# A change to a kernel

A Trainium2 kernel in Tile. Each change is traced through the code before it is run; then its result is given, and at the end why.

## The inputs

From the reference program:

~~~python
D_MODEL = 1024
BATCH = 1
SEQ = 512
DEPTH = 1
N_META = 16
D_FF = 2816
RET_HEADS = 4
RET_DK = 256
RET_DV = 512
RET_CHUNK = 128
ATT_HEADS = 8
ATT_DH = 128
IDX_HEADS = 8
IDX_DH = 64
TOPK_MAX = 256
DSA_QBLOCK = 32
ROPE_THETA = 10000.0
EPS = 1e-6
RET_QK = RET_HEADS * RET_DK
RET_V = RET_HEADS * RET_DV
ATT_W = ATT_HEADS * ATT_DH
IDX_Q = IDX_HEADS * IDX_DH
IN_SPLITS = (RET_QK, RET_QK, RET_V, RET_V, ATT_W, ATT_W, ATT_W, IDX_Q, IDX_DH, IDX_HEADS, D_MODEL, D_MODEL)
D_IN = sum(IN_SPLITS)
kernel_name = 'hybrid_retention_dsa_macaron'
_drawn_inputs = setup_inputs
def setup_inputs(seed: int = 0) -> dict:
    key = jax.random.key(seed)
    ks = jax.random.split(key, 16)
    f32 = jnp.float32
    def dense(k, fan_in, fan_out):
        return jax.random.normal(k, (DEPTH, fan_in, fan_out), f32) * fan_in ** -0.5
    def gain(k, shape):
        return 1.0 + 0.02 * jax.random.normal(k, shape, f32)
    return {
        'x': jax.random.normal(ks[0], (BATCH, SEQ, D_MODEL), f32),
        'meta_tokens': jax.random.normal(ks[1], (N_META, D_MODEL), f32),
        'ffn1_norm': gain(ks[2], (DEPTH, D_MODEL)),
        'ffn1_w_gate': dense(ks[3], D_MODEL, D_FF),
        'ffn1_w_up': dense(ks[4], D_MODEL, D_FF),
        'ffn1_w_down': dense(ks[5], D_FF, D_MODEL),
        'mix_norm': gain(ks[6], (DEPTH, D_MODEL)),
        'w_in': dense(ks[7], D_MODEL, D_IN),
        'w_ret_out': dense(ks[8], RET_V, D_MODEL),
        'w_att_out': dense(ks[9], ATT_W, D_MODEL),
        'w_mix_out': dense(ks[10], D_MODEL, D_MODEL),
        'ffn2_norm': gain(ks[11], (DEPTH, D_MODEL)),
        'ffn2_w_gate': dense(ks[12], D_MODEL, D_FF),
        'ffn2_w_up': dense(ks[13], D_MODEL, D_FF),
        'ffn2_w_down': dense(ks[14], D_FF, D_MODEL),
        'final_norm': gain(ks[15], (D_MODEL,)),
    }
def setup_inputs(seed=0):
    import zlib
    import numpy as np
    out = dict(_drawn_inputs(seed))
    spreads = {}
    factors = {'ffn1_norm': 5.001, 'mix_norm': 3.563, 'ffn2_norm': 7.467, 'final_norm': 2.86}
    for name, (base, spread) in spreads.items():
        noise = np.random.default_rng([zlib.crc32(name.encode()), seed]).standard_normal(out[name].shape)
        drawn = base * np.exp(spread * noise) if base else spread * noise
        out[name] = __import__('jax').numpy.asarray(drawn.astype(out[name].dtype))
    for name, factor in factors.items():
        out[name] = (out[name] * factor).astype(out[name].dtype)
    return out
~~~

## The kernel

This version passes the check below. Parts that the changes do not touch are left out, as marked.

~~~python
import math
from contextlib import ExitStack
import numpy as np
import concourse.bass as bass
import concourse.tile as tile
from concourse import mybir
from concourse.masks import make_identity
from concourse._compat import with_exitstack
F32 = mybir.dt.float32
F32R = mybir.dt.float32r
AF = mybir.ActivationFunctionType
ALU = mybir.AluOpType
PSUM = bass.MemoryType.PSUM
DRAM = bass.MemoryType.DRAM
P = 128
D = 1024
KD = D // P
S = 512
NM = 16
T = S + NM
TX = 576
WPAD = 64
TH = T // 2
XO = 48
FF = 2816
NF = FF // P
# ... lines 27 to 68 left out
def kernel_body(ctx: ExitStack, tc: tile.TileContext, x, meta, g1, wg1, wu1, wd1, gm,
                      w_in, w_ro, w_ao, w_mo, g2, wg2, wu2, wd2, gf, rope, decay, causal, out):
# ... lines 71 to 73 left out
    wg1, wu1, wd1, w_in = wg1[0], wu1[0], wd1[0], w_in[0]
    w_ro, w_ao, w_mo = w_ro[0], w_ao[0], w_mo[0]
    wg2, wu2, wd2 = wg2[0], wu2[0], wd2[0]
    ctx.enter_context(tc.manual_schedule(engines={mybir.EngineType.PE}))
    def pool(name, bufs=1, space=None, side=None):
        kw = {} if space is None else {"space": space}
        if side is not None:
            kw["side"] = side
        return tc.tile_pool(name=name, bufs=bufs, reuse_waits="tile", **kw)
    cpool = ctx.enter_context(tc.tile_pool(name="cpool", bufs=1))
    xpool = ctx.enter_context(tc.tile_pool(name="xpool", bufs=1))
    wpool = ctx.enter_context(tc.tile_pool(name="wpool", bufs=2))
    dpool = ctx.enter_context(tc.tile_pool(name="dpool", bufs=1, space=DRAM))
# ... lines 87 to 95 left out
    def split(src, hi, lo, eng=nc.vector):
        nc.scalar.activation(hi, src, AF.Copy)
        eng.tensor_tensor(lo, src, hi.bitcast(F32), ALU.subtract)
    def split_gain(src, gain, hi, lo):
        ins = nc.scalar.activation(hi, src, AF.Identity, scale=gain)
        nc.vector.scalar_tensor_tensor(lo, src, gain, hi.bitcast(F32), ALU.mult, ALU.subtract)
        return ins
    w_at = [8]
    def load_w(src, nk, n):
        raw = wpool.tile([P, 2048], F32, tag="raw", name="raw", bufs=2)
        v = raw[:, : nk * n].rearrange("p (k c) -> p k c", k=nk)
        nc.sync.dma_start(v, src.rearrange("(k p) c -> p k c", p=P))
        return v
    def split_w(v, eng=nc.vector):
        nk, n = v.shape[1], v.shape[2]
        hi = wpool.tile([P, 1024 + WPAD], F32R, tag="whi", name="whi", bufs=3)[:, w_at[0] :]
        lo = wpool.tile([P, 1024 + WPAD], F32R, tag="wlo", name="wlo", bufs=3)[:, w_at[0] :]
        hv = hi[:, : nk * n].rearrange("p (k c) -> p k c", k=nk)
        lv = lo[:, : nk * n].rearrange("p (k c) -> p k c", k=nk)
        split(v, hv, lv, eng)
        return hv, lv
    def mm3(outs, w, xs, nk, first=True, last=True, onto=False, between=()):
        wh, wl = w
        for k in range(nk):
# ... lines 120 to 123 left out
            for i, (a, b) in enumerate(((wh, xh), (wh, xl), (wl, xh))):
                for o, sl in outs:
                    nc.tensor.matmul(o, a[:, k, :], b[:, sl], start=first and k == 0 and i == 0,
                                     stop=last and k == nk - 1 and i == 2, skip_group_check=onto)
    class Cols:
        def __init__(self, src, c0, n, nk=KD, step=2):
            self.src, self.c0, self.n, self.nk, self.step = src, c0, n, nk, step
# ... lines 131 to 133 left out
        def next(self):
# ... lines 135 to 137 left out
            if j == 0:
                n = min(self.step, self.n - i) * P
                c = self.c0 + i * P
                self.raw = load_w(self.src[: self.nk * P, c : c + n], self.nk, n)
# ... lines 142 to 168 left out
    def rstd_of(col, n, dim, dst, sp, psum, tail):
# ... lines 170 to 172 left out
        r = sp.tile([P, 5], F32, tag="rcol", name="rcol", bufs=2)
        nc.gpsimd.tensor_tensor(r[:, :nb], ms[:, :nb], mhalf[:, :nb], ALU.pow)
        yield True
        yield True
        diag, hi, lo = (tmp() for _ in range(3))
        hi, lo = hi.bitcast(F32R), lo.bitcast(F32R)
        nc.vector.tensor_tensor(diag[:, :S].rearrange("p (b c) -> p b c", b=4),
                                ident.unsqueeze(1).to_broadcast([P, 4, P]),
                                r[:, :4].unsqueeze(2).to_broadcast([P, 4, P]), ALU.mult)
        if n > S:
            nc.vector.tensor_scalar(diag[:, S:n], ident[:, tail : tail + n - S], r[:, 4:5], None, ALU.mult)
        split(diag[:, :n], hi[:, :n], lo[:, :n])
        ps = psum()
        for c0 in range(0, n, S):
            cs = slice(c0, min(c0 + S, n))
            for i, part in enumerate((hi, lo)):
                nc.tensor.matmul(ps[:, cs], ones_r, part[:, cs], start=i == 0, stop=i == 1)
        nc.scalar.activation(dst, ps[:, :n], AF.Copy)
        yield False
    def wide(n):
        return -(-n // 64) * 64
    def add_square(h, ssum, first, tpool, n=T, bufs=2, eng=nc.gpsimd):
        if first:
            nc.scalar.activation(ssum[:, :n], h, AF.Square)
        else:
            sq = tpool.tile([P, wide(n)], F32, tag="sq", name="sq", bufs=bufs)
            nc.scalar.activation(sq[:, :n], h, AF.Square)
            eng.tensor_tensor(ssum[:, :n], ssum[:, :n], sq[:, :n], ALU.add)
    R = cpool.tile([P, T], F32, name="R", tag="R", bufs=2)
    late = {}
    ssum2 = cpool.tile([P, T], F32, name="ssum2", tag="ssum2")
    hd = dpool.tile([KD, P, S], F32, name="hd")
    vst = dpool.tile([6, P, 4, 4, P], F32, name="vst")
    vd = dpool.tile([6, 2, P, P], F32, name="vd")
    fq = dpool.tile([P, 4, S], F32, name="fq")
# ... lines 208 to 220 stand in the diff
        nc.gpsimd.memset(p.tile([P, n], F32, tag=f"gap{n}", name="gap"), 0.0)
    gap(cpool, 8)
    xlast = cpool.tile([P, KD, 32], F32, name="xlast")
    nc.gpsimd.memset(xlast, 0.0)
    def in_two(src, hi, lo):
        nc.scalar.activation(hi, src, AF.Copy)
        return lambda: nc.vector.tensor_tensor(lo, src, hi.bitcast(F32), ALU.subtract)
    def in_two_by_dma(src, hi, lo):
        nc.scalar.activation(hi, src, AF.Copy)
        nc.scalar.activation(lo, src, AF.Copy, scale=-1.0)
        return lambda: nc.gpsimd.dma_start(lo, src, accum_op=ALU.add)
    BUSY = {mybir.EngineType.PE, mybir.EngineType.Activation, mybir.EngineType.DVE}
    def steps_through(steps, ahead=None):
        ws = {}
        def pre(i):
            if i < len(steps):
                steps[i][0]()
        def upper(i):
            if i < len(steps):
                v = steps[i][1]()
                if isinstance(v, tuple):
                    ws[i] = v
                    return
                n, c = v.shape[1:]
                at = (*steps[i], w_at[0])[3]
                hi, lo = (wpool.tile([P, 1024 + WPAD], F32R, tag=t, name=t, bufs=3)[:, at : at + n * c]
                          .rearrange("p (k c) -> p k c", k=n) for t in ("whi", "wlo"))
                ws[i] = (hi, lo, (in_two, in_two_by_dma)[len(steps[i]) > 4](v, hi, lo))
        def lower(i):
            if i < len(steps):
                ws[i][2]()
        for i in range(4):
            pre(i)
        for i in range(2):
# ... lines 255 to 259 left out
        while i < len(steps):
            while begun <= i + (ahead or [4])[0]:
# ... lines 262 to 264 left out
            steps[i][2](ws.pop(i)[:2], lambda: lower(i + 2))
            yield
            i += 1
    class Sevens:
        def __init__(self, n, width, wg, wu):
            self.n, self.th, self.width, self.wg, self.wu = n, n // 2, width, wg, wu
            self.one, self.two = slice(0, n // 2), slice(n // 2, n)
# ... lines 272 to 281 left out
        spill = {}
# ... lines 283 to 287 left out
        def hidden(self, f, src, which=(0, 1)):
            hid = self.hid
            if f not in hid:
                h, l = (self.hidp.tile([P, 2, self.width], F32R, tag=f"h{c}{f // 2 % 3}", name=f"h{c}")[:, :, : self.n]
# ... lines 292 to 295 left out
            return in_two(src, *(hid[f, 2] if len(which) == 2 else hid[f + which[0]]))
        def spare(self, c, name):
            return self.hidp.tile([P, 2, self.width], F32, tag=f"h{c}2", name=name)[:, :, : self.n]
# ... lines 299 to 303 left out
        def quarter(self, r, c):
            return self.xn[r - 1][:, :, (self.one, self.two)[c - 1]]
# ... lines 306 to 320 left out
        def split_x(self, ks, sl):
            for k in ks:
                split(self.xn[k // 4][:, k % 4, sl], *(t[:, sl] for t in xs(k)))
        def moving(self, name):
# ... lines 325 to 327 left out
            k0, sl = {"B11": (0, self.one), "B21": (4, self.one), "B22": (4, self.two)}[name]
# ... lines 329 to 388 left out
        def pair_steps(self, f, soon):
            d, th = {}, self.th
            def take_gate(i, ps, other):
# ... lines 392 to 394 left out
                if other is not None:
# ... lines 396 to 398 left out
                elif i == 2:
                    self.behind.append(lambda: nc.scalar.activation(st[:, 2], ps[:, :th], AF.Silu))
                elif i == 3:
                    nc.scalar.activation(st[:, 3], g[:, 3], AF.Silu)
            def take_up(i, ps, other):
# ... lines 404 to 407 left out
                if other is not None:
# ... lines 409 to 414 left out
                elif soon:
                    nc.vector.tensor_tensor(u[:, 2], ps[:, :th], st[:, 2], ALU.mult)
                    self.hidden(f, tiles[:, 1], (1,))()
                else:
                    nc.scalar.activation(u[:, 2], ps[:, :th], AF.Copy)
                    nc.vector.tensor_tensor(u, u, st, ALU.mult)
                    if f in self.spill:
                        self.spill[f](u)
# ... lines 423 to 432 left out
    fp = f1s.enter_context(pool("f1"))
    later = ExitStack()
    if True:
# ... lines 436 to 471 left out
        def load_first(raw, i, ks):
            src = wg1[:, i * P : (i + 1) * P].rearrange("(k p) c -> p k c", p=P)
            nc.sync.dma_start(raw[:, ks], src[:, ks])
        first_raw = [wpool.tile([P, 2048], F32, tag="raw", name="raw", bufs=2)[:, : KD * P]
                     .rearrange("p (k c) -> p k c", k=KD) for _ in range(2)]
        lo, hi = slice(0, 4), slice(4, 8)
        for cs, ks in zip(half, (lo, hi)):
            for b in range(2):
                load_x(b, cs)
            load_first(first_raw[0], 0, ks)
# ... lines 482 to 488 left out
        def turned(h, ks):
# ... lines 490 to 492 left out
            for i, k in enumerate(ks):
# ... lines 494 to 496 left out
            return ps, hs, w, ks
        def taken(t, i):
            ps, hs, w, ks = t
            xh, xl = xs(ks[i])
            split_gain(ps[:, i * w : (i + 1) * w], gains[:, 0, ks[i] : ks[i] + 1], xh[:, hs], xl[:, hs])
        def kept(t, on_act):
            ps, hs, w, ks = t
            n = len(ks)
            k = slice(ks[0] % 4, ks[-1] % 4 + 1, 2) if n > 1 else slice(ks[0] % 4, ks[0] % 4 + 1)
            dst = hT4[ks[0] // 4][:, k, hs]
# ... lines 507 to 511 left out
        def new_w():
            return [wpool.tile([P, 1024 + WPAD], F32R, tag=n, name=n, bufs=3)[:, w_at[0] : w_at[0] + 1024]
                    .rearrange("p (k c) -> p k c", k=KD) for n in ("whi", "wlo")]
        def gate_part(i, h, ks, which=(0, 1, 2)):
            o, sl = halves(pss[i], CUT0)[0][h]
            w = first_ws[i]
            for k in ks:
                xh, xl = xs(k)
                for j in which:
# ... lines 521 to 530 left out
        with tc.manual_schedule(engines={mybir.EngineType.PE, mybir.EngineType.Activation, mybir.EngineType.DVE}):
# ... lines 532 to 538 left out
            def weights(i, ks):
                split(first_raw[i][:, ks], first_ws[i][0][:, ks], first_ws[i][1][:, ks])
# ... lines 541 to 543 left out
            weights(0, lo)
# ... lines 545 to 553 left out
            weights(0, hi)
# ... lines 555 to 617 left out
        hidp = hids.enter_context(pool("hid"))
        s1 = Sevens(T, TX, wg1, wu1)
        s1.hidp = hidp
        s1.token_sums(ttp)
        one, two = s1.one, s1.two
# ... lines 623 to 629 left out
        with tc.manual_schedule(engines=BUSY):
# ... lines 631 to 647 left out
            s1.sums = s1.rooms = wss.enter_context(pool("ws", 1, side="right"))
# ... lines 649 to 675 left out
        def down(f0, nf, taken_by, order=range(KD), load=load_w):
            raws = {}
            steps = []
            for c in order:
                def pre(c=c):
                    if c % 2 == 0:
                        raws[c] = load(wd1[f0 * P : (f0 + nf) * P, c * P : (c + 2) * P], nf, 2 * P)
                def src(c=c):
                    return raws[c // 2 * 2][:, :, c % 2 * P : (c % 2 + 1) * P]
                def run(w, lower, c=c):
                    ps = [s1.bank("psd")[:, :TH] for _ in range(2)]
                    mm3([(ps[0], one), (ps[1], two)], w, lambda k: s1.hid[f0 + k], nf)
                    lower()
                    s1.catch_up()
                    for p_, sl in zip(ps, (one, two)):
                        nc.vector.scalar_tensor_tensor(hT[c][:, sl], p_, 0.5, hT[c][:, sl], ALU.mult, ALU.add)
                    taken_by(c)
                    s1.next_sum4()
                steps.append((pre, src, run))
            return steps
# ... lines 696 to 698 left out
        def finish(c, half):
            sl = (one, two)[half]
            h, gain, begins = hT[c][:, sl], gains[:, 1, c : c + 1], c == 4 * half
            d = {}
            def upper():
                if (c < 4) == (half == 0):
                    new_x(c, XO)
                xh, total = xs(c)[0][:, sl], late["s"][:, sl]
# ... lines 707 to 710 left out
            def lower():
                xh, xl = (t[:, sl] for t in xs(c))
                total = late["s"][:, sl]
# ... lines 714 to 719 left out
        def turn(tags):
            tags.append(tags.pop(0))
            return tags[-1]
        room_tags, part_tags, raw_tags = ["hh2", "hl2"], ["hh0", "hl0", "hh2", "hl2"], ["R", "ssum2", "R"]
        def one_row(tag):
            return cpool.tile([P, T], F32, tag=tag, name="hraw", bufs=2 if tag == "R" else 1)
        def spill1(f, u):
            k = (f - F0) // 2
            all4 = hidp.tile([P, 2, TX], F32, tag=turn(room_tags), name="ts")[:, :, :T].rearrange("p a (b t) -> p a b t", b=2)
# ... lines 729 to 735 left out
        blocks = {}
# ... lines 737 to 740 left out
        def bring_two(k):
            total, other = one_row("R")[:, :S], one_row("ssum2")[:, :S]
            for t in (total, other):
                in_order(t, wrows1[0][:, k, C2])
            pool_order(total, wrows1[1][:, k, C2], accum_op=ALU.add)
            return [total, other]
        def bring_first(k):
            t = hidp.tile([P, S], F32, tag="wq", name="wq")
            pool_order(t, wrows1[0][:, k, C1])
            return [t]
        def sums1(k):
            total, other, first = blocks["now"]
# ... lines 753 to 757 left out
        def bring_next(k):
            blocks["now"] = bring_two(k + 1)
            pool_order(wx1[3, :, k + 1, :], wrows1[1][:, k + 1, C1])
        def next_first(k):
            if k:
                blocks["now"] += bring_first(k)
        def nothing(k):
            pass
        s1.spill = {f: (lambda u, f=f: s1.behind.append(lambda: spill1(f, u))) for f in range(F0, F1, 2)}
        s1.extra = [lambda k=k, do=do: do(k) for k in range(8) for do in (next_first, nothing, sums1, bring_next)][:31]
        unit, ahead, streams = {}, [4], {}
        def load_row(src, nk, n):
            v = unit["p"].tile([P, T], F32, tag="xr", name="raw", bufs=6)[:, : nk * n].rearrange("p (k c) -> p k c", k=nk)
# ... lines 771 to 776 left out
        def product1(tag, src, which, pool_of, taken, onto=None):
            steps, ws = [], []
            for j in range(4):
                d = {}
                def pre(j=j, d=d, ws=ws):
                    if j % 2 == 0:
                        t = unit["p"].tile([P, 2048], F32, tag="wr", name="raw", bufs=2) if (tag, j) in SPARE_W else \
                            wpool.tile([P, 2048], F32, tag="raw", name="raw", bufs=2)
                        ws.append(t.rearrange("p (k c) -> p k c", k=4))
                    d["w"] = ws[j // 2][:, j % 2 * 2 : j % 2 * 2 + 2]
                    in_order(d["w"], src[:, 2 * j : 2 * j + 2, :])
                    first = tag == "X" or (tag == "Z" and j < 2)
                    d["x"] = one_row(turn(raw_tags)) if first else unit["p"].tile([P, T], F32, tag="xr", name="raw", bufs=6)
                    in_order(d["x"].rearrange("p (k t) -> p k t", k=2), hx1[which, :, 2 * j : 2 * j + 2, :])
                def upper(d=d):
                    hi, lo = (wpool.tile([P, 1024 + WPAD], F32R, tag=t, name=t, bufs=3)[:, w_at[0] :][:, : 2 * S]
                              .rearrange("p (k c) -> p k c", k=2) for t in ("whi", "wlo"))
                    lower_w = in_two(d["w"], hi, lo)
                    xp = hidp.tile([P, 2, TX], F32R, tag=turn(part_tags), name="xp")[:, :, :T]
                    lower_x = in_two(d["x"], xp[:, 0], xp[:, 1])
                    d["xp"] = xp.rearrange("p a (k t) -> p a k t", k=2)
                    return hi, lo, lambda: (lower_w(), lower_x())
                def run(w, lower, j=j, d=d):
                    if j == 0 and onto is None:
                        streams[tag] = [unit[pool_of].tile([P, S], F32, tag="bank", name=f"ps{tag}")[:, :TH] for _ in range(4)]
                    if (tag, j) == ("Q", 0):
                        ahead[0] = 4
                    pss = streams[onto or tag]
                    h, l = (d["xp"][:, i] for i in range(2))
                    first, last = j == 0 and onto is None, j == 3
                    parts = [finish(*i) for i in FINISHED.get((tag, j), ())]
                    begun = 2 - len(parts)
                    for c in range(4):
                        for k in range(2):
                            for i, (a, m) in enumerate(((w[0], h), (w[0], l), (w[1], h))):
                                nc.tensor.matmul(pss[c], a[:, k, c * P : (c + 1) * P], m[:, k, :],
                                                 start=first and k == 0 and i == 0, stop=last and k == 1 and i == 2,
                                                 skip_group_check=onto is not None)
                        if c == 0:
                            lower()
                        if last:
# ... lines 818 to 826 left out
        def added1(*to):
            def taken(c, ps):
                for half, right in to:
                    h = hT[4 * right + c][:, (one, two)[half]]
                    nc.vector.scalar_tensor_tensor(h, ps, 0.5, h, ALU.mult, ALU.add)
            return taken
        def begin_sums(c):
            if c == 0:
                late["R"] = cpool.tile([P, T], F32, name="R2", tag="R", bufs=2)
                late["s"] = cpool.tile([P, T], F32, name="ssum2", tag="ssum2")
# ... lines 837 to 845 left out
        steps = down(0, 4, keep_sums)
        for f in range(F0, NF, 2):
            steps += s1.pair_steps(f, False)
        n_busy = len(steps)
        steps += product1("X", wrows1[0][:, :, C1], 0, "A", added1((0, 0)))
        steps += product1("Z", wrows1[1][:, :, C1], 2, "B", added1((0, 0)))
        steps += down(F1, 2, begin_sums, load=load_row)
# ... lines 853 to 856 left out
        steps += product1("Q", wrows1[1][:, :, C2], 7, "A", last_taken)
        dv = {}
        first, second = slice(0, 2 * P), slice(2 * P, 4 * P)
        def enter_mixer():
# ... lines 861 to 867 left out
            dv["norm"] = rstd_steps(late["s"], T, D, late["R"], fp, lambda: mm_tile("psn"))
# ... lines 869 to 879 left out
        def normed_out(i):
            ps, r = early_ps[i], late["R"][:, early[i][1]]
# ... lines 882 to 892 left out
        def with_norm(ks):
            for k in ks:
                nc.vector.scalar_tensor_tensor(hT[k], hT[k], gains[:, 1, k : k + 1], late["R"], ALU.mult, ALU.mult)
# ... lines 896 to 905 left out
        def split_xn(ks, sl):
            for k in ks:
                split(hT[k][:, sl], *(t[:, sl] for t in xs(k)))
        def early_step(i):
# ... lines 910 to 914 left out
            def run(w, lower):
# ... lines 916 to 919 left out
                elif i == 4:
# ... lines 921 to 998 left out
        class Values:
# ... lines 1000 to 1009 left out
            def sums(self, n, j):
# ... lines 1011 to 1017 left out
                elif n == 3:
# ... lines 1019 to 1049 left out
            def steps(self, nxt, beside):
# ... lines 1051 to 1053 left out
                def step(i):
                    n, name, bank_ = self.PRODUCTS[i // 2]
                    j, onto = i % 2 * 2, i // 2 in (2, 4, 5, 6)
# ... lines 1057 to 1059 left out
                    def run(w, lower):
# ... lines 1061 to 1066 left out
                        for t in range(2):
                            for k in range(2):
                                xh, xl = self.tokens(name, j + k, t)
                                for m, (a, b) in enumerate(((xh, w[0]), (xl, w[0]), (xh, w[1]))):
                                    nc.tensor.matmul(d[bank_][t], a, b[:, k, :], start=not onto and j + k + m == 0,
                                                     stop=j + k == 3 and m == 2, skip_group_check=onto)
# ... lines 1073 to 1118 left out
        blocks["now"] = bring_two(0) + bring_first(0)
        pool_order(wx1[3, :, 0, :], wrows1[1][:, 0, C1])
        pipe = steps_through(steps, ahead)
        with tc.manual_schedule(engines=BUSY):
# ... lines 1123 to 1151 left out
            s1.split_x(range(4, 8), two)
# ... lines 1153 to 1158 left out
            ahead[0] = 6
            bankst.close()
            for name in "AB":
                unit[name] = bankst.enter_context(pool(f"f1{name}", 4, PSUM))
# ... lines 1163 to 1165 left out
    w_at[0] = 0
# ... lines 1167 to 1172 left out
    def rope_swap(ps, cos, sin, half, n, eng=nc.gpsimd):
        a, b = tmp(), tmp()
        av, bv = a[:, :n], b[:, :n]
        for r in range(0, P, 2 * half):
            lo, hi = slice(r, r + half), slice(r + half, r + 2 * half)
            nc.scalar.activation(bv[hi], ps[lo], AF.Copy)
            nc.scalar.activation(bv[lo], ps[hi], AF.Copy)
# ... lines 1180 to 1183 left out
    def index_steps():
# ... lines 1185 to 1189 left out
        for j in (3, 2, 1):
            n = P * (j + 1)
            for h0 in range(0, IH, 2):
# ... lines 1193 to 1195 left out
                for i, (a, b) in enumerate(((qh, ikh), (qh, ikl), (ql, ikh))):
                    for ps, r in zip(pair, (0, 64)):
                        nc.tensor.matmul(ps[:, :n], a[r : r + 64, qs], b[r : r + 64, :n], start=i == 0, stop=i == 2)
                rels = [tmp() for _ in pair]
                for rel, ps in zip(rels, pair):
# ... lines 1201 to 1225 left out
        src = vst[i].rearrange("p c b d -> p c (b d)")
# ... lines 1227 to 1264 left out
    if True:
# ... lines 1266 to 1295 left out
        def index_keys(i):
# ... lines 1297 to 1300 left out
            elif i == 1:
# ... lines 1302 to 1344 left out
        def decayed(h):
# ... lines 1346 to 1348 left out
            for kb in range(5):
# ... lines 1350 to 1352 left out
                ks = slice(kb * P, kb * P + kn)
                for k in range(2):
                    for i, (a, b) in enumerate(((rk[k][0], rq[k][0]), (rk[k][0], rq[k][1]), (rk[k][1], rq[k][0]))):
                        nc.tensor.matmul(ps[:kn, :n], a[:, ks], b[:, KQ[kb] :],
# ... lines 1357 to 1405 left out
        def norm_diag(h):
            d = heads[h]
            diag = tmp()[:, :S]
            d["diag"] = hi, lo = [tmp()[:, :S].bitcast(F32R) for _ in range(2)]
            TT(diag.rearrange("p (b c) -> p b c", b=4), ident.unsqueeze(1).to_broadcast([P, 4, P]),
               d["rcol"][:, :4].unsqueeze(2).to_broadcast([P, 4, P]), ALU.mult)
            return in_two(diag, hi, lo)
# ... lines 1413 to 1432 left out
        def tiles(key, src, c0, n, nk=KD, width=P):
            def one(i):
                def pre():
                    if i % 2 == 0:
                        m = min(2, n - i) * width
                        raws[key, i] = load_w(src[: nk * P, c0 + i * width : c0 + i * width + m], nk, m)
# ... lines 1439 to 1446 left out
        def proj(name, sl, between, behind):
            def run(w, lower):
                if sl is None:
# ... lines 1450 to 1457 left out
        def steps_of(tiles_, runs, *how):
            return [(*t, r, 0, *how) for t, r in zip(tiles_, runs)]
        THREE = ((2, pair), (4, pair), (7, pair))
        def gates_of(h):
# ... lines 1462 to 1468 left out
            def behind_1(ps):
# ... lines 1470 to 1473 left out
                elif h > 1:
                    two_normed_parts(p, 0)
            def behind_2(ps):
# ... lines 1477 to 1479 left out
                elif h > 1:
                    two_normed_parts(p, 2)
            def behind_3(ps):
# ... lines 1483 to 1487 left out
                    picks["steps"] = select_steps()
                elif h == 1:
# ... lines 1490 to 1501 left out
            elif h:
                some_picks = (3, lambda: pick(1))
                inside = [(sums,), (spread,), (some_picks,), (some_picks,)]
            runs = [proj("psrg", REAL, i, b) for i, b in zip(inside, (behind_0, behind_1, behind_2, behind_3))]
# ... lines 1506 to 1699 left out
    def bring_blocks(k):
        ts = []
        for tag, (half, cs) in zip(("R", "R", "ssum2", "score3"), BLOCKS):
            ts.append(block_room(tag))
            tc.keep_in_program_order(nc.sync.dma_start(ts[-1], wrows[half][:, k, cs]))
        return ts
    def block_sums(k, *ts):
        for i, (to, x, y, op) in enumerate(BLOCK_SUMS):
            tc.keep_in_program_order(nc.vector.tensor_tensor(ts[to], ts[x], ts[y], op))
            nc.sync.dma_start(wx[i, :, k, :], ts[to])
    def out_tile(ps):
        w = ao_cols.next()
        mm3([(ps, slice(0, S))], w, lambda k: ao_parts[k], KD - 1, onto=True)
# ... lines 1713 to 1716 left out
    with pool("ao") as ao:
        vo = [ao.tile([P, AH, S], F32R, tag=f"vo{i}", name="vo") for i in range(2)]
        ao_parts = [(vo[0][:, c, :], vo[1][:, c, :]) for c in range(AH)]
        with pool("at") as at:
# ... lines 1721 to 1811 left out
            for h in range(AH):
                more = h + 1 < AH
                scores(q, k)
                if h > 1:
                    block_sums(h - 2, *blocks)
                    blocks = bring_blocks(h - 1)
# ... lines 1818 to 1834 left out
                if h == 1:
                    blocks = bring_blocks(0)
# ... lines 1837 to 1842 left out
        mgp = mgs.enter_context(pool("mgp", 1, side="right"))
        mg = []
        with pool("ou") as ou:
            tp.update(pool=ou, bufs=3)
            sa = []
            for c in range(2):
                t = ou.tile([P, S], F32, tag="gate", name="gate", bufs=1)
                nc.scalar.dma_start(t, gd[c])
                gate_acc(c, t)
            n_left = ga.at
            while ga.at < ga.n:
                sa.append(gate_a(sm_tile("psga")))
            psats = [out_tile_ends(*a) for a in psats]
            for c in range(KD):
                if c < len(psats):
                    ps = psats[c]
                else:
                    w = ao_cols.next()
                    ps = sm_tile("psat")
                    mm3([(ps, slice(0, S))], w, lambda k: ao_parts[k], KD)
                if c < n_left:
                    t = ou.tile([P, S], F32, tag="sa", name="sa", bufs=3)
                    nc.scalar.dma_start(t, gd[KD + c])
                else:
                    t = sa[c - n_left]
                nc.vector.scalar_tensor_tensor(t, t, 1.0, ps, ALU.add, ALU.mult)
                if c in doubled:
                    nc.vector.tensor_tensor(t, t, acc_r[c], ALU.add)
                else:
                    nc.vector.scalar_tensor_tensor(t, t, 0.5, acc_r[c], ALU.mult, ALU.add)
                mh = mgp.tile([P, S], F32R, tag=f"mh{c}", name="mh")
                ml = mgp.tile([P, S], F32R, tag=f"ml{c}", name="ml")
                if c in doubled:
                    nc.scalar.activation(mh, t, AF.Copy, scale=0.5)
                    nc.vector.scalar_tensor_tensor(ml, t, 0.5, mh.bitcast(F32), ALU.mult, ALU.subtract)
# ... lines 1878 to 1887 stand in the diff
    hTok = [hpool.tile([P, D], F32, tag=f"hTok{b}", name=f"hTok{b}") for b in range(4)]
    ssum3 = hpool.tile([P, S], F32, tag="ssum3", name="ssum3")
    R3 = hpool.tile([P, S], F32, tag="R3", name="R3")
    s2 = Sevens(S, S, wg2, wu2)
    s2.sums = ctx.enter_context(pool("sums2", 1))
    with pool("om") as ou:
        tp.update(pool=ou, bufs=3)
        def to_tokens(c, hc):
            ps = sm_tile("psht")
            for b in range(4):
                nc.tensor.transpose(ps[:, b * P : (b + 1) * P], hc[:, b * P : (b + 1) * P], ident)
            for b in range(4):
                nc.scalar.activation(hTok[b][:, c * P : (c + 1) * P], ps[:, b * P : (b + 1) * P], AF.Copy)
        cols = Cols(w_mo, 0, KD)
        pend = None
        for c in range(KD):
            hc = ou.tile([P, S], F32, tag="hc", name="hc", bufs=4)
            nc.scalar.dma_start(hc, hd[c])
            w = cols.next()
            ps = sm_tile("psmo")
            mm3([(ps, slice(0, S))], w, lambda k: mg[k], KD)
            if pend:
                to_tokens(*pend)
            nc.vector.tensor_tensor(hc, ps, hc, ALU.add)
            h, l = new_x(c)
            if c % 4 == 0:
                s2.new_scaled()
            xc = s2.xn[c // 4][:, c % 4, :]
            nc.scalar.activation(xc, hc, AF.Identity, scale=gains[:, 2, c : c + 1])
            split(xc, h[:, :S], l[:, :S])
            add_square(hc, ssum3, c == 0, ou, S)
            pend = (c, hc)
        last_tokens = lambda a=pend: to_tokens(*a)
        RS = slice(0, S)
        norm = rstd_steps(ssum3, S, D, R3, ou, lambda: sm_tile("psn"))
# ... lines 1923 to 1937 left out
    R = R3
    mixps.close()
    with pool("hid2") as hidp, ExitStack() as later:
        s2.hidp, s2.banks = hidp, later.enter_context(pool("f2ps", 8, PSUM))
        s2.token_sums(later.enter_context(pool("tt2")))
        s2.rooms = later.enter_context(pool("rooms2"))
        one, two = s2.one, s2.two
# ... lines 1945 to 1980 left out
        def products(ps, b, k, w, j, first, last, onto=False):
            h, l = s2.hid[k]
            bs = slice(b * P, (b + 1) * P)
            for i, (a, m) in enumerate(((h, w[0]), (h, w[1]), (l, w[0]))):
                nc.tensor.matmul(ps, a[:, bs], m[:, j, :], start=first and i == 0, stop=last and i == 2,
                                 skip_group_check=onto)
        def down(f0, nf, n, taken_by):
            d = {}
            steps = []
            for at in range(n):
                c, k0 = divmod(at * 2, nf)
                def pre(at=at, c=c, k0=k0):
                    if at % 2 == 0:
                        d["raw"] = wpool.tile([P, 2048], F32, tag="raw", name="raw", bufs=2).rearrange("p (k c) -> p k c", k=4)
                    d[at] = d["raw"][:, at % 2 * 2 : at % 2 * 2 + 2]
                    rows = slice((f0 + k0) * P, (f0 + k0 + 2) * P)
                    nc.sync.dma_start(d[at], wd2[rows, c * S : (c + 1) * S].rearrange("(k p) c -> p k c", p=P))
                def run(w, lower, c=c, k0=k0):
                    if k0 == 0:
                        d["ps"] = [s2.bank("psd") for _ in range(4)]
                    for b in range(4):
                        for k in range(k0, k0 + 2):
                            products(d["ps"][b], b, f0 + k, w, k - k0, k == 0, k == nf - 1)
                        if b == 1:
                            lower()
                            s2.catch_up()
                    if k0 == nf - 2:
                        for b in range(4):
                            add_sums(b, slice(c * S, (c + 1) * S), d["ps"][b])
                            taken_by(b, c)
                    s2.next_sum4()
                steps.append((pre, lambda at=at: d[at], run))
            return steps, d
        def keep(b, c):
            pass
        fin = {}
        def square_sum(b, i, cs):
            junk = fin["p"].tile([P, 512], F32, tag="junk", name="junk", bufs=2)
            nc.scalar.activation(junk[:, : cs.stop - cs.start], hTok[b][:, cs], AF.Square,
                                 accum_out=fin["sums"][:, b, i : i + 1])
        def mean(b, i, last):
            at = fin["sums"][:, b, i : i + 1]
            nc.vector.tensor_scalar(at, at, 1.0 / D, fin["sums"][:, b, i - 1 : i] if i else EPS, ALU.mult, ALU.add)
            if last:
                r = fin["p"].tile([P, 1], F32, tag="fr", name="fr", bufs=4)
                nc.gpsimd.tensor_tensor(r, at, mhalf[:, 0:1], ALU.pow)
                return r
        def gain(b, cs):
            h = hTok[b][:, cs]
            nc.vector.tensor_tensor(h, h, fin["gfb"][:, cs], ALU.mult)
        def finish(b, i, cs, last=False):
            square_sum(b, i, cs)
            gain(b, cs)
            return mean(b, i, last)
        def leave(b, r):
            rows = slice(b * P, (b + 1) * P)
            nc.vector.tensor_scalar(hTok[b][:, :512], hTok[b][:, :512], r, None, ALU.mult)
            nc.sync.dma_start(out[rows, :512], hTok[b][:, :512])
            nc.scalar.activation(hTok[b][:, 512:], hTok[b][:, 512:], AF.Copy, scale=r)
            nc.scalar.dma_start(out[rows, 512:], hTok[b][:, 512:])
        room_tags, part_tags, raw_tags = ["hh2", "hl2"], ["hh0", "hl0", "hh2", "hl2"], [0, 1, 0, 2]
        def turn(tags):
            tags.append(tags.pop(0))
            return tags[-1]
        def spill(f, u):
            k = (f - F0) // 2
            ts = hidp.tile([P, 2, S], F32, tag=turn(room_tags), name="ts").rearrange("p a (b t) -> p (a b) t", b=2)
            for i, (a, b) in enumerate(((u[:, 1], u[:, 0]), (u[:, 3], ts[:, 0]), (u[:, 3], u[:, 1]), (u[:, 2], ts[:, 1]))):
# ... lines 2049 to 2055 stand in the diff
                return cpool.tile([P, T], F32, tag="R", name="hraw", bufs=2)[:, :S]
            if i == 1:
                return cpool.tile([P, T], F32, tag="ssum2", name="hraw")[:, :S]
            return hpool.tile([P, S], F32, tag="ssum3", name="hraw")
# ... lines 2060 to 2106 stand in the diff
                    for b in range(2):
                        add_sums(2 * half + b, cs, pss[b])
            return taken
        def finished(half, i, cs, last=False):
            rs = {}
            for b in (2 * half, 2 * half + 1):
                behind.append(lambda b=b: rs.update({b: finish(b, i, cs, last)}))
            if last:
                for b in (2 * half, 2 * half + 1):
                    behind.append(lambda b=b: leave(b, rs[b]))
        def lower_left_done(pss):
            added((1, C1))(pss)
            finished(1, 0, C1)
        def lower_half_done(pss):
            added((1, C2), (0, C2))(pss)
            finished(1, 1, C2, True)
        def upper_left_done(pss):
            added((0, C1))(pss)
            finished(0, 0, C1)
        steps = down(0, 4, 4, keep)[0]
        for f in range(F0, NF, 2):
# ... lines 2128 to 2134 stand in the diff
        steps += product("V", wx[1], 6, lower_half_done, "X")
# ... lines 2136 to 2142 stand in the diff
            next(pipe)
            nc.vector.tensor_tensor(pr[:, 0, :], psus[0], st[0], ALU.mult)
            lower = s2.hidden(2, pr[:, 0, :], (0,))
            s2.add_t(4, s2.quarter(2, 1), s2.ts[2])
            lower()
            next(pipe)
            next(pipe)
            nc.vector.tensor_tensor(pr[:, 1, :], psus[1], st[1], ALU.mult)
            s2.hidden(2, pr[:, 1, :], (1,))()
            next(pipe)
            s2.split_t(3)
            for k in range(KD):
                new_x(k)
            s2.split_x(range(4), one)
            next(pipe)
            s2.split_x(range(4, 8), one)
            next(pipe)
            s2.split_x(range(4, 8), two)
            s2.split_t(4)
            for _ in range(n_busy - 3):
                next(pipe)
            later.close()
            fp = fin["p"] = later.enter_context(pool("f2"))
            ends = later.enter_context(pool("f2px", 2, PSUM))
            s2.banks = ends
            next(pipe)
            s2.banks = later.enter_context(pool("f2pe", 6, PSUM))
            next(pipe)
            gfb = fin["gfb"] = fp.tile([P, D], F32, tag="gfb", name="gfb")
            nc.sync.dma_start(gfb, gf.partition_broadcast(P))
            fin["sums"] = fp.tile([P, 4, 4], F32, tag="sums", name="sums")
            ahead[0] = 8
            for _ in pipe:
                pass
# ... lines 2177 to 2186 stand in the diff
            square_sum(0, 1, C2)
            r0 = mean(0, 1, True)
            gain(0, C2)
            for cs, at in zip(quarters, ats):
                add_sums(1, at, pss[1][:, cs])
            for i, at in enumerate(ats):
                square_sum(1, 1 + i, at)
            leave(0, r0)
            mean(1, 1, False)
            gain(1, ats[0])
            r1 = mean(1, 2, True)
            rows = slice(P, 2 * P)
            for cs in quarters:
                nc.scalar.activation(hTok[1][:, cs], hTok[1][:, cs], AF.Copy, scale=r1)
                nc.scalar.dma_start(out[rows, cs], hTok[1][:, cs])
            a, b = (hTok[1][:, at] for at in ats)
            nc.vector.tensor_scalar(a, a, r1, None, ALU.mult)
            nc.sync.dma_start(out[rows, ats[0]], a)
            nc.vector.scalar_tensor_tensor(b, b, r1, fin["gfb"][:, ats[1]], ALU.mult, ALU.mult)
            nc.sync.dma_start(out[rows, ats[1]], b)
_INS = ["x", "meta_tokens", "ffn1_norm", "ffn1_w_gate", "ffn1_w_up", "ffn1_w_down", "mix_norm", "w_in",
        "w_ret_out", "w_att_out", "w_mix_out", "ffn2_norm", "ffn2_w_gate", "ffn2_w_up", "ffn2_w_down",
        "final_norm"]
_OUTS = [((1, 512, 1024), "float32")]
def kernel(**inputs):
    import concourse.bacc as _bacc
    from concourse.bass_utils import run_bass_kernel_spmd as _run
    nc = _bacc.Bacc("TRN2", target_bir_lowering=False, num_devices=1)
    arrays, args = {}, []
    given = {name: np.ascontiguousarray(inputs[name]) for name in _INS}
    given.update(_constants())
    for name, a in given.items():
        arrays[f"in_{name}_dram"] = a
        args.append(nc.dram_tensor(f"in_{name}_dram", a.shape, mybir.dt.from_np(a.dtype), kind="ExternalInput").ap())
    for i, (shape, dtype) in enumerate(_OUTS):
# ... lines 2222 to 2227 left out
~~~

## The check

Each version is built for the chip and then run in the instruction-level simulator with its race detector on. The run must end, and the outputs must be finite and agree with the reference within bounds. A version can fail by a data race, a semaphore race, a deadlock, NaN or inf, wrong values, a read of memory that it has not written, or a refusal by the build. The simulator fills memory that was never written with NaN and refuses most reads of bytes that still belong to an earlier tile. Tile gives a tile its slot at its first write; tiles of one tag take their slots in the order in which the code first writes them, while other ready work may be reordered; a deadlock over slots is found when the kernel is built.

## Change 1, to the kernel above

~~~diff
--- before.py
+++ after.py
@@ -208,13 +208,14 @@
     fs = dpool.tile([P, 4, S], F32, name="fs")
     fk = dpool.tile([2, P, T], F32, name="fk")
     gd = dpool.tile([2 * KD, P, S], F32, name="gd")
-    hx = dpool.tile([8, P, 8, S // 2], F32, name="hx")
-    wx = dpool.tile([4, P, 8, S], F32, name="wx")
+    hx = dpool.tile([8, P, 9, S // 2], F32, name="hx")
+    wx = dpool.tile([4, P, 9, S], F32, name="wx")
     hx1 = dpool.tile([8, P, 8, TH], F32, name="hx1")
     wx1 = dpool.tile([4, P, 8, S], F32, name="wx1")
     F0, F1 = 4, 20
     C1, C2 = slice(0, S), slice(S, D)
-    wrows1, wrows = (w[F0 * P : F1 * P, :].rearrange("(k two p) c -> two p k c", two=2, p=P) for w in (wd1, wd2))
+    wrows1, wrows = (w[F0 * P : f1 * P, :].rearrange("(k two p) c -> two p k c", two=2, p=P)
+                     for w, f1 in ((wd1, F1), (wd2, NF)))
     BLOCK_SUMS = ((1, 2, 1, ALU.add), (2, 0, 2, ALU.subtract), (0, 1, 0, ALU.subtract), (3, 3, 0, ALU.subtract))
     BLOCKS = ((0, C1), (1, C2), (0, C2), (1, C1))
     def gap(p, n):
@@ -1878,10 +1879,10 @@
                 else:
                     split(t, mh, ml)
                 mg.append((mh, ml))
-                if c in (1, 4):
-                    block_sums(6 + c // 4, *blocks)
-                    if c == 1:
-                        blocks = bring_blocks(7)
+                if c in (1, 4, 6):
+                    block_sums((6, 7, 8)[c // 2 - c // 6], *blocks)
+                    if c < 6:
+                        blocks = bring_blocks(7 + c // 4)
     rtabs.close()
     f1s.close()
     hpool = ctx.enter_context(pool("hpool", 1))
@@ -2049,7 +2050,7 @@
                 nc.gpsimd.tensor_tensor(ts[:, i], a, b, ALU.subtract)
             for i, t in enumerate((u, ts)):
                 nc.gpsimd.dma_start(hx[4 * i : 4 * i + 4, :, k, :].rearrange("o p t -> p o t"), t)
-        s2.spill = {f: (lambda u, f=f: spill(f, u)) for f in range(F0, F1, 2)}
+        s2.spill = {f: (lambda u, f=f: spill(f, u)) for f in range(F0, NF, 2)}
         def part_raw():
             i = turn(raw_tags)
             if i == 0:
@@ -2060,47 +2061,53 @@
         streams, ahead, behind = {}, [4], []
         def product(tag, src, which, taken, onto=None):
             steps, ws = [], []
-            for j in range(4):
-                d = {}
+            for j in range(5):
+                d = {"nk": 2 if j < 4 else 1}
                 def pre(j=j, d=d, ws=ws):
-                    late = ahead[0] > 4
-                    if j % 2 == 0:
+                    late, nk = ahead[0] > 4, d["nk"]
+                    ks = slice(2 * j, 2 * j + nk)
+                    if j == 4:
+                        ws.append(fin["p"].tile([P, S], F32, tag="wr1", name="raw", bufs=2).rearrange("p (k c) -> p k c", k=1))
+                    elif j % 2 == 0:
                         t = fin["p"].tile([P, 2048], F32, tag="wr", name="raw", bufs=4) if late else \
                             wpool.tile([P, 2048], F32, tag="raw", name="raw", bufs=2)
                         ws.append(t.rearrange("p (k c) -> p k c", k=4))
-                    d["w"] = ws[j // 2][:, j % 2 * 2 : j % 2 * 2 + 2]
-                    nc.sync.dma_start(d["w"], src[:, 2 * j : 2 * j + 2, :])
-                    d["x"] = fin["p"].tile([P, S], F32, tag="xr", name="hraw", bufs=8) if late else part_raw()
-                    nc.sync.dma_start(d["x"].rearrange("p (k t) -> p k t", k=2), hx[which, :, 2 * j : 2 * j + 2, :])
+                    d["w"] = ws[j // 2][:, j % 2 * 2 : j % 2 * 2 + nk]
+                    nc.sync.dma_start(d["w"], src[:, ks, :])
+                    x_at = fin["p"].tile([P, S], F32, tag="xr", name="hraw", bufs=8) if late else part_raw()
+                    d["x"] = x_at[:, : nk * 2 * P]
+                    nc.sync.dma_start(d["x"].rearrange("p (k t) -> p k t", k=nk), hx[which, :, ks, :])
                 def upper(d=d):
-                    hi, lo = (wpool.tile([P, 1024 + WPAD], F32R, tag=t, name=t, bufs=3)[:, w_at[0] :][:, : 2 * S]
-                              .rearrange("p (k c) -> p k c", k=2) for t in ("whi", "wlo"))
+                    nk = d["nk"]
+                    hi, lo = (wpool.tile([P, 1024 + WPAD], F32R, tag=t, name=t, bufs=3)[:, w_at[0] :][:, : nk * S]
+                              .rearrange("p (k c) -> p k c", k=nk) for t in ("whi", "wlo"))
                     lower_w = in_two(d["w"], hi, lo)
-                    xp = hidp.tile([P, 2, S], F32R, tag=turn(part_tags), name="xp")
+                    xp = hidp.tile([P, 2, S], F32R, tag=turn(part_tags), name="xp")[:, :, : nk * 2 * P]
                     lower_x = in_two(d["x"], xp[:, 0], xp[:, 1])
-                    d["xp"] = xp.rearrange("p a (k t) -> p a k t", k=2)
+                    d["xp"] = xp.rearrange("p a (k t) -> p a k t", k=nk)
                     return hi, lo, lambda: (lower_w(), lower_x())
                 def run(w, lower, j=j, d=d):
                     if j == 0 and onto is None:
                         streams[tag] = [s2.bank(f"ps{tag}") for _ in range(2)]
                     pss = streams[onto or tag]
                     for b in range(2):
-                        half_product(pss[b], d, w, b, j == 0 and onto is None, j == 3, onto is not None)
+                        half_product(pss[b], d, w, b, j == 0 and onto is None, j == 4, onto is not None)
                         if b == 0:
                             lower()
                             s2.catch_up()
                             if behind:
                                 behind.pop(0)()
-                    if j == 3:
+                    if j == 4:
                         taken(pss)
                 steps.append((pre, upper, run, d))
             return steps
         def half_product(ps, d, w, b, first, last, onto, cs=slice(0, S)):
             h, l = (d["xp"][:, i, :, b * P : (b + 1) * P] for i in range(2))
-            for k in range(2):
+            nk = d["nk"]
+            for k in range(nk):
                 for i, (a, m) in enumerate(((h, w[0]), (h, w[1]), (l, w[0]))):
                     nc.tensor.matmul(ps[:, cs], a[:, k, :], m[:, k, cs], start=first and k == 0 and i == 0,
-                                     stop=last and k == 1 and i == 2, skip_group_check=onto)
+                                     stop=last and k == nk - 1 and i == 2, skip_group_check=onto)
         def added(*to):
             def taken(pss):
                 for half, cs in to:
@@ -2128,7 +2135,6 @@
             steps += s2.pair_steps(f, False)
         n_busy = len(steps)
         steps += product("X", wrows[0][:, :, C1], 0, added((0, C1)))
-        steps += down(F1, 2, 2, keep)[0]
         steps += product("Y", wx[0], 4, added((1, C2)))
         steps += product("U", wx[2], 5, added((1, C1)), "X")
         steps += product("W", wx[3], 3, lower_left_done, "Y")
@@ -2136,7 +2142,7 @@
         steps += product("Z", wrows[1][:, :, C1], 2, upper_left_done)
         last = product("Q", wrows[1][:, :, C2], 7, None)
         held = []
-        steps += last[:2] + [(*t[:2], lambda w, lower: held.append(w)) for t in last[2:]]
+        steps += last[:3] + [(*t[:2], lambda w, lower: held.append(w)) for t in last[3:]]
         pipe = steps_through([t[:3] for t in steps], ahead)
         with tc.manual_schedule(engines=BUSY):
             next(pipe)
@@ -2177,10 +2183,10 @@
             assert not behind
             pss = streams["Q"]
             quarters = (slice(0, 256), slice(256, 512))
-            for d, w in zip((last[2][3], last[3][3]), held):
+            for d, w in zip((last[3][3], last[4][3]), held):
                 half_product(pss[0], d, w, 0, False, w is held[1], False)
             for cs in quarters:
-                for d, w in zip((last[2][3], last[3][3]), held):
+                for d, w in zip((last[3][3], last[4][3]), held):
                     half_product(pss[1], d, w, 1, False, w is held[1], cs.start > 0, cs)
             ats = [slice(S + cs.start, S + cs.stop) for cs in quarters]
             add_sums(0, C2, pss[0])
~~~

### Trace

1. The diff, hunk by hunk.
   - Hunk 1: `hx` and `wx` (DRAM) grow from 8 to 9 in their third dimension. `wrows` for `wd2` now covers rows `F0 * P : NF * P`; `wrows1` keeps `F1`.
   - Hunk 2: in the `for c in range(KD)` loop, `block_sums` runs at c in (1, 4, 6) with index `(6, 7, 8)[c // 2 - c // 6]`, and `bring_blocks(7 + c // 4)` runs when c < 6.
   - Hunk 3: `s2.spill` covers f in `range(F0, NF, 2)`.
   - Hunk 4: `product` has five steps. The fifth has `nk` 1 and a new tag `wr1` in `fin["p"]`. `half_product` takes `nk` from `d`.
   - Hunk 5: `down(F1, 2, 2, keep)` is removed.
   - Hunks 6 and 7: the held steps of `Q` become `last[3:]`, and the tail uses `last[3]` and `last[4]`.

2. Shapes of hunk 1. `wd2` has FF = 2816 = 22·128 rows. Rows 4·128 to 22·128 are 18 blocks, and `(k two p)` with two=2 gives k = 9. `wrows1` has blocks 4 to 20, which is 16 blocks and k = 8, matching `wx1` and `hx1` at 8. `wrows` indices run 0..8, as do `hx` and `wx`. This closes.

3. Hunk 3. `k = (f - F0) // 2` gives 0 at f = 4, 7 at f = 18 and 8 at f = 20. `hx[4 * i : 4 * i + 4, :, k, :]` with i in (0, 1) fills all eight planes at k = 8. The printed line `if f in self.spill: self.spill[f](u)` reaches f = 20, since `for f in range(F0, NF, 2)` includes it. The reads `hx[which, :, 8:9, :]` therefore have a writer.

4. Hunk 5. The removed `down(F1, 2, 2, keep)` covered hidden blocks 20 and 21 for both column halves. The fifth step of each product takes that pair through the k = 8 blocks instead. Arithmetically this replaces it, provided that `hx` and `wx` hold the right data for every k in 0..8.

5. Who writes `wx`? The only printed writer is `nc.sync.dma_start(wx[i, :, k, :], ts[to])` in `block_sums(k, ...)`, for i = 0..3. In the head loop, `if h == 1: blocks = bring_blocks(0)`, and from h = 2 on `block_sums(h - 2, *blocks)` is followed by `bring_blocks(h - 1)`. With AH = 8, h = 2 sums block 0 and brings 1; h = 5 sums 3 and brings 4; h = 7 sums 5 and brings 6. After the loop `blocks` holds block 6 and `wx` holds k = 0..5.

6. Hunk 2 by hand.
   - c = 1: 1 // 2 - 1 // 6 = 0 - 0 = 0, so `block_sums(6, *blocks)` runs on block 6. Then `bring_blocks(7 + 0)` brings block 7.
   - c = 4: 4 // 2 - 4 // 6 = 2 - 0 = 2, so the tuple gives 8. `block_sums(8, *blocks)` runs on block 7's data and stores it at k = 8. Then `bring_blocks(7 + 1)` brings block 8.
   - c = 6: 6 // 2 - 6 // 6 = 3 - 1 = 2, which gives 8 again. `block_sums(8, *blocks)` stores block 8's sums at k = 8, over the earlier ones.

   Index 1 of the tuple, the value 7, is never selected.

7. Does another line write `wx[:, :, 7, :]`? The old line was `block_sums(6 + c // 4, *blocks)` with c in (1, 4), so c = 4 was the call that wrote k = 7. The head loop stops at k = 5. `wx1` is a separate tile. No other printed line stores into `wx`. The bytes of `wx` at k = 7, in all four planes, stay unwritten.

8. Are those bytes read? `product("Y", wx[0], 4, ...)`, `product("U", wx[2], 5, ...)`, `product("W", wx[3], 3, ...)` and `product("V", wx[1], 6, ...)` each run j = 0..4. At j = 3, `nk` is 2 and `ks = slice(6, 8)`, so `nc.sync.dma_start(d["w"], src[:, ks, :])` reads k = 6 and k = 7. The k = 7 half was never written. `in_two(d["w"], hi, lo)` and the matmuls would take that half next. Nothing masks it.

9. Is the double store at k = 8 a race? Both stores are in Tile on the same DRAM tile, which tracks the write-after-write. Issue order on the sync queue alone would not suffice, as the Trainium skill's DMA page says two DMAs on one engine are not ordered, but Tile's semaphores cover the pair. The final content is block 8's sums.

10. Hunk 4, the new operands. At j = 4, `wr1` is [P, 512], viewed as k = 1, and `d["w"]` is `ws[2][:, 0:1]`. `hi` and `lo` take `: S`, and `xp` is cut to 256 columns, viewed as k = 1, t = 256. `half_product` loops one k and stops at `k == nk - 1`. Each output stays at 512 fp32, one PSUM bank. The accumulation for `onto` still starts only on the first stream's j = 0 and the second stream goes on with `start` false. These close.

11. Is `fin["p"]` set before the j = 4 `pre` of `X`? With `ahead` at 4, that `pre`, at step n_busy + 4, is reached when i = n_busy. Printed `next(pipe)` calls before `fp` number 7 plus n_busy - 3, which is n_busy + 4. How many of these are start-up yields lies in lines 255 to 259, left out. No failure can be shown there. The extra space is 2 × 2 KiB per partition; the total cannot be formed from the printed lines.

12. Hunks 6 and 7. `last[:3]` runs j = 0..2, and j = 3 and 4 are held. `last[1]` lowers j = 3 and `last[2]` lowers j = 4, through `lower(i + 2)`. The two held weight pairs fit in `bufs=3` and the two held `xp` in four rotating tags. The tail zips `last[3][3]` and `last[4][3]` with `held`, and each `d` carries its `nk`. This closes.

13. Weighing. The index expression at c = 4 is 2, not 1, so `wx` at k = 7 has no writer and four products read it on every schedule. The first such read is Y's j = 3 weight DMA. The cause is a read of never-written DRAM; NaN is its consequence, so that label comes second. The start-up yield count and the space remain open but show no fault. The forecast is a failure by reading memory that was never written.

Verdict before the run: it reads memory that it has not written, or goes out of bounds (chance of passing: 3 in 100).

### Result

The version produced NaN or inf.

~~~text
NonfiniteError: wx_90 has 65536 nan elements, 50%
~~~

## Trying a fix

Steps 6 to 8 found this. `wx_90` is `wx`: a j = 3 weight read takes 128 × 2 × 512 = 131072 elements, and its k = 7 half is the 65536 reported. The index must give 0, 1, 2 at c = 1, 4, 6; `c // 3` does.

~~~diff
--- before.py
+++ after.py
@@ -1881,5 +1881,5 @@
                 mg.append((mh, ml))
                 if c in (1, 4, 6):
-                    block_sums((6, 7, 8)[c // 2 - c // 6], *blocks)
+                    block_sums(6 + c // 3, *blocks)
                     if c < 6:
                         blocks = bring_blocks(7 + c // 4)
~~~

The calls now store blocks 6, 7 and 8 at their own k, matching what `bring_blocks` fetched, so every plane of `wx` is written once before the products read it. No tile, slot or space is added, and the failing version already built and reached `wx`. Still untested are the later streams, the held `Q` steps and the bounds on values with nine blocks; their printed arithmetic closes, so a pass is likely. Chance of passing: 90 in 100.

The patched version passed the check.

The pass confirms the cause and the slots that `6 + c // 3` gives, and it exercises what the forecast left untested: the later streams, the held `Q` steps and the values over nine blocks. The patch cures the fault: each block's sums go to their own k, nothing of the change is given up and no order is added. The other hunks passed only together, so none is proven alone, and the patched version was not run on a chip.

## Why change 1 failed

A reader's slice of a DRAM tile needs a writer for every k in it, and a store to a wrong k leaves its own slot empty and writes another's. Here k = 8 still ended right, because block 8's sums were stored there last. Before the change, `6 + c // 4` at c in (1, 4) gave 6 and 7, the last blocks of eight. By the code a chip would be harmed too: the four products would multiply whatever bytes DRAM held at k = 7. That was not run.

The trace in hindsight. The forecast was right about the cause, and steps 6 to 8 decided it. It put the NaN label second; the run reported the fault as NaN, found in `wx` itself. Step 11 rested on left-out lines for the start-up yields, and its space total was not formed; the patched version's pass, with those lines unchanged, settles both doubts as far as the simulator goes.

To carry over. When a change replaces an index formula for a longer list of blocks, evaluate it at every loop value that reaches it and compare the set of slots written with the set the readers slice. Check also that each slot gets its own block's data, since a permuted index fills the same set.
